# A change to a kernel

A Trainium2 kernel in Tile. Each change is traced through the code before it is run; then its result is given, and at the end why.

## The inputs

From the reference program:

~~~python
D_MODEL = 1024
BATCH = 1
SEQ = 1024
DEPTH = 2
GRID_W = 64
CTX_LEN = 256
N_MIXERS = 2
EPS = 1e-6
S5_GC = 16
S5_G = D_MODEL // S5_GC
S5_P = 64
MLA_H = 16
MLA_NOPE = 64
MLA_ROPE = 32
MLA_V = 64
MLA_QL = D_MODEL // 2
MLA_KVL = D_MODEL // 4
MLA_QK = MLA_NOPE + MLA_ROPE
ROPE_BASE = 10000.0
Q_BLOCK = 128
FFN_HIDDEN = ((8 * D_MODEL + 3 * 256 - 1) // (3 * 256)) * 256
kernel_name = 'hybrid_s5_mla_adaln_prefix_trunk'
_drawn_inputs = setup_inputs
def setup_inputs(seed: int = 0) -> dict:
    key = jax.random.key(seed)
    ks = iter(jax.random.split(key, 64))
    f32 = jnp.float32
    D = D_MODEL
    NA = (DEPTH + 1) // 2
    NB = DEPTH // 2
    def nrm(shape, scale):
        return jax.random.normal(next(ks), shape, f32) * scale
    n = jnp.arange(S5_P, dtype=f32)
    return {
        'x': nrm((BATCH, SEQ, D), 1.0),
        'c': nrm((BATCH, D), 1.0),
        'ctx': nrm((BATCH, CTX_LEN, D), 1.0),
        'c_ctx': nrm((D,), 1.0),
        'mod_w': nrm((DEPTH, D, 6 * D), 0.5 * D ** -0.5),
        'mod_b': nrm((DEPTH, 6 * D), 0.02),
        'norm_mix': 1.0 + nrm((DEPTH, D), 0.02),
        'norm_ffn': 1.0 + nrm((DEPTH, D), 0.02),
        'ffn_w_in': nrm((DEPTH, D, 2 * FFN_HIDDEN), D ** -0.5),
        'ffn_w_out': nrm((DEPTH, FFN_HIDDEN, D), FFN_HIDDEN ** -0.5),
        's5_w_in': nrm((NA, D, D), D ** -0.5),
        's5_A_re': -0.5 + nrm((NA, 2, S5_G, S5_P), 0.01),
        's5_A_im': math.pi * n + nrm((NA, 2, S5_G, S5_P), 0.01),
        's5_log_step': jax.random.uniform(next(ks), (NA, 2, S5_G), f32, math.log(1e-3), math.log(1e-1)),
        's5_B_re': nrm((NA, 2, S5_G, S5_P, S5_GC), (2 * S5_GC) ** -0.5),
        's5_B_im': nrm((NA, 2, S5_G, S5_P, S5_GC), (2 * S5_GC) ** -0.5),
        's5_C_re': nrm((NA, 2, S5_G, S5_GC, S5_P), S5_P ** -0.5),
        's5_C_im': nrm((NA, 2, S5_G, S5_GC, S5_P), S5_P ** -0.5),
        's5_D': nrm((NA, D), 1.0),
        's5_w_glu': nrm((NA, D, 2 * D), D ** -0.5),
        's5_w_out': nrm((NA, D, D), D ** -0.5),
        'mla_w_in': nrm((NB, D, MLA_QL + MLA_KVL + MLA_ROPE), D ** -0.5),
        'mla_q_a_norm': 1.0 + nrm((NB, MLA_QL), 0.02),
        'mla_kv_a_norm': 1.0 + nrm((NB, MLA_KVL), 0.02),
        'mla_w_q_b': nrm((NB, MLA_QL, MLA_H * MLA_QK), MLA_QL ** -0.5),
        'mla_w_kv_b': nrm((NB, MLA_KVL, MLA_H * (MLA_NOPE + MLA_V)), MLA_KVL ** -0.5),
        'mla_q_norm': 1.0 + nrm((NB, MLA_QK), 0.02),
        'mla_k_norm': 1.0 + nrm((NB, MLA_QK), 0.02),
        'mla_w_o': nrm((NB, MLA_H * MLA_V, D), (MLA_H * MLA_V) ** -0.5),
    }
def setup_inputs(seed=0):
    import zlib
    import numpy as np
    out = dict(_drawn_inputs(seed))
    spreads = {}
    factors = {'ctx': 7.948,
     'c_ctx': 3.31,
     'norm_mix': 8.0,
     'norm_ffn': 6.52,
     's5_A_re': 8.0,
     's5_A_im': 3.028,
     's5_log_step': 3.649,
     's5_B_re': 4.44,
     's5_B_im': 4.391,
     's5_C_re': 4.298,
     's5_C_im': 4.118,
     'mla_q_a_norm': 8.0,
     'mla_kv_a_norm': 8.0,
     'mla_w_q_b': 2.831,
     'mla_q_norm': 8.0,
     'mla_k_norm': 8.0}
    for name, (base, spread) in spreads.items():
        noise = np.random.default_rng([zlib.crc32(name.encode()), seed]).standard_normal(out[name].shape)
        drawn = base * np.exp(spread * noise) if base else spread * noise
        out[name] = __import__('jax').numpy.asarray(drawn.astype(out[name].dtype))
    for name, factor in factors.items():
        out[name] = (out[name] * factor).astype(out[name].dtype)
    return out
~~~

## The kernel

This version passes the check below. Parts that the changes do not touch are left out, as marked.

~~~python
import math
import numpy as np
import concourse.bass as bass
import concourse.tile as tile
from concourse import mybir
F32 = mybir.dt.float32
F32R = mybir.dt.float32r
I32 = mybir.dt.int32
AF = mybir.ActivationFunctionType
ALU = mybir.AluOpType
AX = mybir.AxisListType
PSUM = bass.MemoryType.PSUM
DRAM = bass.MemoryType.DRAM
D = 1024
SEQ = 1024
CTX = 256
TB = 8
JC = CTX // TB
JL = SEQ // TB
J = JC + JL
TOK = CTX + SEQ
HID = 2816
NH = HID // 128
G = 64
P = 64
C16 = 16
HEADS = 16
QK = 96
EPS = 1e-6
GRID_W = 64
ROPE = 32
ROPE_BASE = 10000.0
MAGIC = 12582912.0
TWO_PI_DOWN = 6.283185
# ... lines 35 to 38 left out
SCALE = QK ** -0.5
def _units(w):
    k, n = w.shape
    return np.ascontiguousarray(
        w.reshape(k // 128, 128, n // 128, 128).transpose(2, 1, 0, 3)).reshape(n // 128, 128, k)
def _swap_index():
    i = np.arange(ROPE).reshape(2, 2, ROPE // 4)
    return i[:, ::-1].reshape(-1)
def _rope_rows():
    half = ROPE // 2
    n = np.arange(SEQ)
    row = (n // GRID_W).astype(np.float32)
    col = (n % GRID_W).astype(np.float32)
    inv = np.float32(ROPE_BASE) ** (-np.arange(0, half, 2, dtype=np.float32) / np.float32(half))
    ang = np.stack([row[:, None] * inv, col[:, None] * inv], axis=1).astype(np.float32)
    cos, sin = np.cos(ang), np.sin(ang)
    c = np.stack([cos, cos], axis=2).reshape(SEQ, ROPE).T
    s = np.stack([-sin, sin], axis=2).reshape(SEQ, ROPE).T
    order = (8 * np.arange(JL)[None, :] + np.arange(TB)[:, None]).reshape(-1)
    return c[:, order].astype(np.float32), s[:, order].astype(np.float32)
# ... lines 59 to 114 left out
    def twice(u, v):
        return np.concatenate([u, v]).reshape(128, -1)
# ... lines 117 to 136 left out
    kv = a["mla_w_kv_b"][0].reshape(CTX, HEADS, 128)
# ... lines 138 to 150 left out
def trunk(tc, I, out, dbg=None):
# ... lines 152 to 155 left out
        def __init__(self, e):
            self.e = e
        def __getattr__(self, n):
            f = getattr(self.e, n)
            def call(*a, **k):
                r = f(*a, **k)
                if pinned:
                    tc.keep_in_program_order(r)
                return r
            return call
    V, S, Q, T, D_ = (Engine(e) for e in (nc.vector, nc.scalar, nc.gpsimd, nc.tensor, nc.sync))
    dma = D_.dma_start
    def mul(o, a, b, e=V):
        e.tensor_tensor(o, a, b, op=ALU.mult)
    def add(o, a, b, e=V):
        e.tensor_tensor(o, a, b, op=ALU.add)
    def sub(o, a, b, e=V):
        e.tensor_tensor(o, a, b, op=ALU.subtract)
    def ts(o, a, s1, s2, o0, o1, e=V):
        e.tensor_scalar(o, a, s1, s2, op0=o0, op1=o1)
    def copy(o, a):
        S.activation(o, a, AF.Copy)
    def split(h, l, x):
        S.activation(h, x, AF.Copy)
        V.tensor_tensor(l, x, h.bitcast(F32), op=ALU.subtract)
    def split_in(h, l, e):
        l32 = l.bitcast(F32)
        copy(h, l32)
        sub(l, l32, h.bitcast(F32), e)
    opened = []
    def pool(name, bufs=1, side="left", space=None):
        kw = {} if space is None else {"space": space}
        cm = tc.tile_pool(name=name, bufs=bufs, side=side, reuse_waits="tile", **kw)
        p = cm.__enter__()
        opened.append((p, cm))
        return p
    def close(*ps):
        for p in ps:
            i = [k for k, (q, _) in enumerate(opened) if q is p][0]
            opened.pop(i)[1].__exit__(None, None, None)
    def finish():
        for p in [q for q, _ in reversed(opened)]:
            close(p)
        dcm.__exit__(None, None, None)
    cp = pool("root")
    wp = pool("w", 3)
    dcm = tc.tile_pool(name="dr", bufs=1, space=DRAM)
    dp = dcm.__enter__()
    pp = None
    def psA():
        return pp.tile([128, 2, 512], F32, name="psA", tag="psA", bufs=2)
    def psB(n=4):
        return pp.tile([128, 512], F32, name="psB", tag="psB", bufs=n)
    def load_w(ap, n):
        raw = wp.tile([128, 1024], F32, name="wr", tag="wr")
        h = wp.tile([128, 1024], F32R, name="wh", tag="wh")
        l = wp.tile([128, 1024], F32R, name="wl", tag="wl")
        dma(raw[:, :n * 128], ap)
        split(h[:, :n * 128], l[:, :n * 128], raw[:, :n * 128])
        return h, l
    def weights(specs):
        raws = []
        def ahead(k):
            while len(raws) < min(k, len(specs)):
                ap, n = specs[len(raws)]
                raws.append(wp.tile([128, 1024], F32, name="wr", tag="wr"))
                dma(raws[-1][:, :n * 128], ap)
        def get(i=[0]):
            ahead(i[0] + 3)
            raw, n = raws[i[0]], specs[i[0]][1]
            i[0] += 1
            h = wp.tile([128, 1024], F32R, name="wh", tag="wh")
            l = wp.tile([128, 1024], F32R, name="wl", tag="wl")
            split(h[:, :n * 128], l[:, :n * 128], raw[:, :n * 128])
            return h, l
        ahead(2)
        return get
    def mm3(outs, w, xs, nk, ks=None):
        h, l = w
        for k in range(nk) if ks is None else ks:
            wk = slice(k * 128, k * 128 + 128)
            for i, (ww, part) in enumerate(((l, 0), (h, 1), (h, 0))):
                for n, o in enumerate(outs):
                    T.matmul(o, ww[:, wk], xs(k, n)[part],
                             start=(k == 0 and i == 0), stop=(k == nk - 1 and i == 2))
    def const(name, w, p=cp):
        t = p.tile([128, w], F32, name=name)
        dma(t, I[name])
        return t
    ident = const("ident", 128)
# ... lines 246 to 249 left out
    gm = const("gm", 9)
    rsel = const("rsel", 4)
    eps = cp.tile([128, 1], F32, name="eps")
    V.memset(eps, EPS)
    hpi = cp.tile([128, 1], F32, name="hpi")
    V.memset(hpi, math.pi / 2)
    magic = cp.tile([128, 1], F32, name="magic")
    V.memset(magic, MAGIC)
    modv = [cp.tile([128, 48, 2], F32, name=f"mod{l}") for l in range(2)]
    amul = cp.tile([128, 4, 8, 2], F32, name="amul")
    def mod_bias(l, i0, i1):
        add(modv[l][:, i0:i1, :], modv[l][:, i0:i1, :],
            modb[:, l * 48 + i0:l * 48 + i1, None].to_broadcast([128, i1 - i0, 2]))
    def mod_gain(l, half):
        i = (1 if half == 0 else 4) * 8
        n = 2 * l + half
        V.scalar_tensor_tensor(amul[:, n], modv[l][:, i:i + 8, :], 1.0,
                               gn[:, n * 8:n * 8 + 8, None].to_broadcast([128, 8, 2]),
                               op0=ALU.add, op1=ALU.mult)
    def mshift(l, half, ft, v):
        return modv[l][:, (0 if half == 0 else 24) + ft, v:v + 1]
    def mgate(l, half, ft, v):
        return modv[l][:, (16 if half == 0 else 40) + ft, v:v + 1]
    def square(o, x):
        S.activation(o, x, AF.Square)
    def rstd_of(p, acc, dim, ncol, nsub, pst, r=None):
        pt = pst()
        w = ncol // nsub
        for n in range(nsub):
            T.matmul(pt[:, n, :w], ones, acc[:, n * w:n * w + w], start=True, stop=True)
        if r is None:
            r = p.tile([128, 640], F32, name="rst", tag="nr", bufs=1)[:, :ncol]
        S.activation(acc.rearrange("p (n w) -> p n w", n=nsub), pt[:, :nsub, :w], AF.Sqrt,
                     bias=eps, scale=1.0 / dim)
        V.reciprocal(r, acc)
        return r
    def modnorm(p, xs, ncol, nsub, ranges, l, half, outs, pst, nb=3, spare=None):
        acc = spare[0] if spare else p.tile([128, ncol], F32, name="acc", tag="nacc", bufs=1)
        for f in range(8):
            if f == 0:
                square(acc, xs[0])
            else:
                sq = spare[f] if spare else p.tile([128, ncol], F32, name="sq", tag="ns", bufs=nb)
# ... lines 293 to 298 left out
        for ft in range(8):
            t = xs[ft] if spare else p.tile([128, ncol], F32, name="nt", tag="ns", bufs=nb)
# ... lines 301 to 306 left out
            yield
    def step(g, n=1):
        for _ in range(n):
            if g is not None:
                next(g, None)
    def mixed(t):
        return t.rearrange("p (t j) -> p t j", j=J)
    R0 = ((lambda t: mixed(t)[:, :, 0:JC], 1), (lambda t: mixed(t)[:, :, JC:J], 0))
    RL = ((lambda t: t, 0),)
    def hl_of(tiles, w):
        return lambda k, n: (tiles[k][:, 0, n * w:n * w + w], tiles[k][:, 1, n * w:n * w + w])
    ubd = [dp.tile([TB, C16, 8, J], F32, name=f"ub{f}") for f in range(8)]
    ybd = [dp.tile([128, TOK], F32, name=f"yb{f}") for f in range(8)]
    ktd = [dp.tile([4, 32, 240], F32, name=f"kd{f}") for f in range(16)]
    xld = dp.tile([128, 8, SEQ], F32, name="xld")
    qd = dp.tile([HEADS, 2, 128, 512], F32, name="qd")
    kd = dp.tile([HEADS, 128, TOK], F32, name="kdr")
    vd = dp.tile([HEADS, 128, 10, 64], F32, name="vd")
    rkd = dp.tile([8, 10, 2, 128], F32, name="rkd")
    rsd = dp.tile([HEADS, SEQ], F32, name="rsd")
    od = dp.tile([HEADS, 2, 128, 512], F32, name="od")
# ... lines 328 to 330 left out
    GD = 2 * G
    r8 = sl.tile([128, GD], F32, name="r8")
    f8 = sp.tile([128, GD], F32, name="f8")
    bp = [sp.tile([128, TB, GD], F32, name=n) for n in ("bpr", "bpi")]
    cpw = [sp.tile([128, TB, GD], F32, name=n) for n in ("cpr", "cpi")]
    bb1 = sp.tile([128, GD + 1, C16], F32, name="bb1")
    bb2 = sp.tile([128, GD, C16], F32, name="bb2")
    sg = const("sg", 3, sp)
    def frac(o, y, n):
        ts(n, y, MAGIC, MAGIC, ALU.add, ALU.subtract)
        sub(o, y, n)
    def trig(c, s, f, a, scale=TWO_PI_DOWN):
        S.activation(a, f, AF.Abs)
        S.activation(s, f, AF.Sin, scale=scale)
        S.activation(c, a, AF.Sin, scale=-TWO_PI_DOWN, bias=hpi)
    def mod_first(st):
        cT = st.tile([128, 8, 2], F32, name="cT")
        dma(cT.rearrange("p a b -> p (a b)"), I["cT"])
        S.activation(cT, cT, AF.Silu)
        m2 = st.tile([128, 512], F32, name="m2")
        Q.memset(m2, 0.0)
        pts = [psB() for _ in range(4)]
        for k in range(8):
            mw = st.tile([128, 2048], F32, name="mw", bufs=3)
# ... lines 355 to 360 left out
        pt = psB()
# ... lines 362 to 367 left out
    def discretise(st):
        W = GD
        def small(name, dt=F32):
            return st.tile([128, W], dt, name=name)
# ... lines 372 to 377 left out
        def tanh_exp(o, x):
            S.activation(t1, x, AF.Tanh, scale=0.5)
            ts(t2, t1, -1.0, 1.0, ALU.mult, ALU.add)
            V.reciprocal(t2, t2)
            ts(t1, t1, 1.0, 1.0, ALU.mult, ALU.add)
            mul(o, t1, t2)
# ... lines 384 to 403 left out
        pr = st.tile([128, 9, W], F32, name="pr")
        pi = st.tile([128, 9, W], F32, name="pi")
# ... lines 406 to 416 left out
        m1 = st.tile([128, 8, W], F32, name="m1")
        m3_ = st.tile([128, 8, W], F32, name="m3")
# ... lines 419 to 429 left out
        def by_d(t, d):
            return t.rearrange("p t (r d) -> p t r d", d=2)[:, :, :, d]
# ... lines 432 to 458 left out
        for g0 in range(0, GD, gh):
            b1 = st.tile([128, gh, C16], F32, name="b1")
            b2 = st.tile([128, gh, C16], F32, name="b2")
            tb = st.tile([128, gh, C16], F32, name="tb")
# ... lines 463 to 475 left out
    def load_x(p, c):
        x = p.tile([128, 8, 640], F32, name="xc", bufs=1)
        for f in range(0, 8, 2):
            dma(x[:, f:f + 2], I["xT"][:, f:f + 2, c * 640:c * 640 + 640])
        return x
    def w_in_norm(p, xc):
        acc = p.tile([128, 640], F32, name="acc", tag="nacc", bufs=1)
        square(acc, xc[:, 0])
        for f in range(1, 8):
            sq = p.tile([128, 640], F32, name="sq", tag="ns", bufs=3)
            square(sq, xc[:, f])
            add(acc, acc, sq, (V, Q)[f % 2])
        yield
        r = rstd_of(p, acc, D, 640, 2, psA)
        for f in range(8):
            mul(xc[:, f], xc[:, f], r, (V, Q)[f % 2])
        yield
    def w_in_mod(xc, f):
        t = xc[:, f]
        for view, v in R0:
            ts(view(t), view(t), amul[:, 0, f, v:v + 1], mshift(0, 0, f, v), ALU.mult, ALU.add)
    def w_in_split(xc, f):
        o = hp.tile([128, 2, 640], F32R, name="h")
        split(o[:, 0], o[:, 1], xc[:, f])
        return o
    def w_in_mm(c, h, beside):
        for m in range(8):
            w = load_w(I["swi"][m], 8)
            pt = psA()
            mm3([pt[:, 0, :320], pt[:, 1, :320]], w, hl_of(h, 320), 8)
            ut = hp.tile([128, 640], F32, name="ut", bufs=2)
            copy(ut.rearrange("p (n w) -> p n w", n=2), pt[:, :, :320])
            for t in range(4):
                dma(ubd[m][4 * c + t].rearrange("c g j -> g c j"), ut[:, t * J:t * J + J])
            beside(m)
# ... lines 511 to 525 left out
    def beside(m):
        step(g)
        if m == 3:
            for f in range(8):
                w_in_mod(x, f)
# ... lines 531 to 542 left out
    def load_c(q):
        c = ge.tile([128, 2, 8, C16], F32, name="cc", bufs=3)
        dma(c.rearrange("p a b c -> p a (b c)"), I["c12"][q])
        coef[q] = c
    def sign_c(q):
        c = coef[q]
        S.activation(c[:, 0], c[:, 0], AF.Copy, scale=sg[:, 1:2])
    sh = [128, 4, TB, C16]
    def stack_a(k):
        k0 = 4 * k
        c = coef[k // 2][:, :, 4 * (k % 2):4 * (k % 2) + 4]
        def pw(t):
            return t.rearrange("p t g -> p g t")[:, k0:k0 + 4, :, None].to_broadcast(sh)
        def cf(t):
            return t[:, :, None, :].to_broadcast(sh)
        def one(name, p_, x1, x2, op, e, p, nb):
            u = ge.tile(sh, F32, name="su", tag="su" + name, bufs=1)
            a = p.tile(sh, F32, name=name, tag=name, bufs=nb)
            mul(a, pw(p_[0]), cf(x1), e)
            mul(u, pw(p_[1]), cf(x2), e)
            e.tensor_tensor(a, a, u, op=op)
            return a.rearrange("p g t c -> p g (t c)")
        bs = one("sb", bp, bb1[:, k0:k0 + 4], bb2[:, k0:k0 + 4], ALU.add, Q, ge, 2)
        cs = one("sc", cpw, c[:, 0], c[:, 1], ALU.subtract, V, gp, 7)
        cw = gp.tile([128, 4, 128], F32, name="cw", bufs=7)
# ... lines 568 to 570 left out
    def stack_b(k):
# ... lines 572 to 576 left out
        pt = psB()
        for s in range(4):
            T.transpose(pt[:, s * 128:s * 128 + 128], bs[:, s], ident)
        bt = gp.tile([128, 4, 192], F32, name="bt", bufs=4)
# ... lines 581 to 586 left out
            def b2(d):
                kk = 4 * k + 2 * gi + d
                return bb1[:, kk:kk + 2, :].rearrange("p a b -> p (a b)")
# ... lines 590 to 596 left out
    def lag_out(q):
        kt = gp.tile([128, 240], F32, name="kt", bufs=1)
        copy(kt, pks.pop(q)[:, :240])
        V.scalar_tensor_tensor(kt[:, 112:128], dmask, dk[:, q:q + 1], kt[:, 112:128], op0=ALU.mult, op1=ALU.add)
        dma(ktd[q].rearrange("s c k -> (s c) k"), kt)
    def lag_in(q):
        mt = gp.tile([128, 4, 128], F32, name="mt", bufs=3)
        for t in range(TB):
            dma(mt[16 * t:16 * t + 16],
                ktd[q][:, 0:16, 16 * (7 - t):16 * (7 - t) + 128].rearrange("g c k -> c g k"))
        mts[q] = mt
    def load_u(ft):
        ug = gp.tile([128, 8, J], F32, name="ug")
        dma(ug, ubd[ft].rearrange("t c g j -> (t c) g j"))
        return ug
    ugs, gys, tab, tys = {}, {}, {}, {}
    NPC, NW, NGY = 2, 2, 2
    sh4 = [128, 4, J]
    def tables_a(n):
        ty = wp.tile([128, 1024], F32, name="ty", tag="wr")[:, :4 * J].rearrange("p (a b) -> p a b", a=4)
        tn = wp.tile([128, 1024], F32, name="tn", tag="wh")[:, :4 * J].rearrange("p (a b) -> p a b", a=4)
        for i in range(4):
            S.activation(ty[:, i], idx[:, (i % 2) * J:(i % 2) * J + J], AF.Copy, scale=f8[:, 4 * n + i:4 * n + i + 1])
        S.activation(tn, ty, AF.Identity, bias=magic)
        tys[n] = ty, tn
    def tables_b(n):
        ty, tn = tys[n]
        V.scalar_tensor_tensor(ty, tn, MAGIC, ty, op0=ALU.subtract, op1=ALU.subtract)
    def tables_c(n):
        ty, tn = tys.pop(n)
        tcs = gp.tile(sh4, F32, name="tcs", bufs=4)
        tsn = gp.tile(sh4, F32, name="tsn", bufs=4)
        trig(tcs, tsn, ty, tn, sg[:, 2:3])
        tab[n] = tcs, tsn
# ... lines 631 to 650 left out
    def in_products(n):
        bt, ug = stb[n][0], ugs[n // 4]
        va = []
        for sw in range(2):
            v = psA()
            for i in range(4):
                T.matmul(v[:, i // 2, (i % 2) * J:(i % 2) * J + J], bt[:, i, 64 * sw:64 * sw + 128],
                         ug[:, (2 * n + i // 2) % 8], start=True, stop=True)
            va.append(v)
        return va
    def in_turn(n, va):
        pq = []
        for v, t, nm in zip(va, tab[n], ("pc", "pq")):
            p_ = gt.tile(sh4, F32, name=nm, tag=nm, bufs=NPC)
            mul(p_.rearrange("p (g d) j -> p g (d j)", g=2), v[:, :, :2 * J],
                t.rearrange("p (g d) j -> p g (d j)", g=2))
            pq.append(p_)
        return pq
    def in_sum(pq):
        w = gt.tile([128, 4, J + 1], F32, name="ww", bufs=NW)
        add(w[:, :, :J], pq[0], pq[1], Q)
        copy(w[:, 1::2, J:J + 1], w[:, 1::2, 0:1])
        z = wp.tile([128, 1024], F32, name="zz", tag="wl")[:, :4 * J].rearrange("p (a b) -> p a b", a=4)
        Q.memset(z[:, 0::2, 0:1], 0.0)
        Q.memset(z[:, 1::2, JC - 1:JC], 0.0)
        return w, z
    def scans(n, w, z):
        def scan(o, x_, i, init):
            m_ = o.shape[-1]
            V.tensor_tensor_scan(o, r8[:, 4 * n + i:4 * n + i + 1].to_broadcast([128, m_]), x_,
                                 init, op0=ALU.mult, op1=ALU.add)
        for i in (1, 3):
            scan(z[:, i, 0:JC - 1][:, ::-1], w[:, i, 1:JC][:, ::-1], i, 0.0)
        for i in (0, 2):
            scan(z[:, i, 1:J], w[:, i, 0:J - 1], i, 0.0)
        for i in (1, 3):
            scan(z[:, i, JC:J][:, ::-1], w[:, i, JC + 1:J + 1][:, ::-1], i, z[:, i, 0:1])
    def turn_back(n, z):
        qc = gt.tile(sh4, F32, name="qc", bufs=2)
        qs = gt.tile(sh4, F32, name="qs", bufs=2)
        mul(qc, z, tab[n][0])
        mul(qs, z, tab[n][1])
        return qc, qs
    def out_products(n, rot):
        _, cs, cw = stb.pop(n)
        ug, mt = ugs[n // 4], mts[n // 2]
        py = psB()
        for gi in range(2):
            o = py[:, gi * J:gi * J + J]
            T.matmul(o, mt[:, (2 * n + gi) % 4], ug[:, (2 * n + gi) % 8], start=True, stop=False)
            for d in range(2):
                for i in range(2):
                    T.matmul(o, (cs, cw)[i][:, 2 * gi + d], rot[i][:, 2 * gi + d],
                             start=False, stop=d == 1 and i == 1)
        return py
    def out_copy(n, py):
        f = n // 4
        if n % 4 == 0:
            gys[f] = gt.tile([128, 8, J], F32, name="gy", bufs=NGY)
        gl = (2 * n) % 8
        copy(gys[f][:, gl:gl + 2], py[:, :2 * J].rearrange("p (g j) -> p g j", g=2))
    def store_y(f_):
        dst = ybd[f_].rearrange("(g c) (t j) -> t c g j", g=8, t=TB)
        for t in range(TB):
            dma(dst[t], gys[f_][16 * t:16 * t + 16])
# ... lines 716 to 764 left out
    def tA():
        return hA.tile([128, 2, 640], F32R, name="ha", tag="ha")
    def raw_y(c, ft):
        o = tA()
        dma(o[:, 1].bitcast(F32), ybd[ft][:, 640 * c:640 * c + 640])
        return o
# ... lines 771 to 775 left out
    x = xp.tile([128, 8, TOK], F32, name="x")
    hB = pool("hB", 9)
    s0 = pool("s0")
    sbc = s0.tile([128, 2, 1024], F32, name="sbc")
    def mod_row(l, i, vecs=(0, 1)):
        w = wp.tile([128, 1024], F32, name="wr", tag="wr")
        dma(w, I["mt0"][i - 16] if l == 0 else I["mt1"][i])
        for v in vecs:
            scr = s0.tile([128, 1024], F32, name="scr", tag="scr", bufs=1)
            V.scalar_tensor_tensor(scr, w, 1.0, sbc[:, v, :], op0=ALU.mult, op1=ALU.mult,
                                   accum_out=modv[l][:, i, v:v + 1])
    def tB():
        return hB.tile([128, 2, 640], F32R, name="hb", tag="hb")
    def norm0(p, c, l, half, h, new, spare=None):
        def outs(ft):
            h.append(new())
            return h[-1]
        return modnorm(p, [x[:, f, c * 640:c * 640 + 640] for f in range(8)], 640, 2, R0, l, half, outs, psA, 3, spare)
    def resid0(m, pv, c0, half):
        for n in range(2):
            for v, js in ((1, slice(0, JC)), (0, slice(JC, J))):
                xv = mixed(x[:, m, c0 + n * 320:c0 + n * 320 + 320])[:, :, js]
                V.scalar_tensor_tensor(xv, mixed(pv[:, n])[:, :, js], mgate(0, half, m, v), xv,
                                       op0=ALU.mult, op1=ALU.add)
    def halves(t):
        return t.rearrange("p (n w) -> p n w", n=2)
    def gelu_y(o):
        y = s0.tile([128, 640], F32, name="gy", tag="gy", bufs=2)
        S.activation(y, o[:, 1].bitcast(F32), AF.Gelu_apprx_tanh)
        split(o[:, 0], o[:, 1], y)
    def load_gy(c, out_):
        for ft in range(8):
            o = raw_y(c, ft)
            gelu_y(o)
            out_.append(o)
            yield
# ... lines 812 to 815 left out
    for c in range(2):
        av = []
        for m in range(8):
# ... lines 819 to 825 left out
            sg = s0.tile([128, 2, 320], F32, name="sg", tag="sg", bufs=2)
# ... lines 827 to 852 left out
        for m in range(8):
            wt = load_w(I["swo"][m], 8)
            pt = psA()
            mm3([pt[:, 0, :320], pt[:, 1, :320]], wt, hl_of(av, 320), 8)
            step(bg, rate)
            resid0(m, pt[:, :, :320], c * 640, 0)
    if dbg.get("stop") == 2:
        dma(dbg["x"], x)
        return finish()
    GROUPS = (5, 5, 6, 6)
    def ffn(p, new, l, h, nsub, w, resid_to, pst, extra=lambda i: None, bg=None):
        def hidden(i):
            pts = []
            for m in (i, NH + i):
                wt = load_w(I[f"fi{l}"][m], 8)
                pt = pst()
                mm3([pt[:, n, :w] for n in range(nsub)], wt, hl_of(h, w), 8)
                pts.append(pt[:, :nsub, :w])
            sg = p.tile([128, nsub, w], F32, name="sg", tag="sg", bufs=2)
            S.activation(sg, pts[0], AF.Silu)
            mul(sg, pts[1], sg)
            o = new()
            split(o[:, 0].rearrange("p (n w) -> p n w", n=nsub),
                  o[:, 1].rearrange("p (n w) -> p n w", n=nsub), sg)
            extra(i)
            return o
        def project(i0, tiles):
            n_ = len(tiles)
            last = i0 + n_ == NH
            for m in range(8):
                wt = load_w(I[f"fo{l}"][m][:, i0 * 128:(i0 + n_) * 128], n_)
                pt = pst()
                mm3([pt[:, n, :w] for n in range(nsub)], wt, hl_of(tiles, w), n_)
                if last:
                    step(bg)
                resid_to(m, pt[:, :nsub, :w], last)
        i0 = 0
        pend = None
        for gsz in GROUPS:
# ... lines 892 to 894 left out
            for i in range(1, gsz):
                tiles.append(hidden(i0 + i))
                if i0 + gsz == NH:
                    step(bg)
            pend = (i0, tiles)
            i0 += gsz
        project(*pend)
        step(bg, 13)
    h1, h2, h3 = [], [], []
    def extra0(i):
        mod_row(1, i, (0, 1) if i < 16 else (0,))
        if i == 15:
            mod_bias(1, 0, 16)
            mod_gain(1, 0)
    def extra1(i):
        for k in (22 + 2 * i, 23 + 2 * i):
            if k < 48:
                mod_row(1, k, (0,))
        if i == 13:
            add(modv[1][:, 16:48, 0], modv[1][:, 16:48, 0], modb[:, 64:96])
            V.scalar_tensor_tensor(amul[:, 3, :, 0], modv[1][:, 32:40, 0], 1.0, gn[:, 24:32],
                                   op0=ALU.add, op1=ALU.mult)
    def resid_ffn0(c):
        def f(m, pv, last):
            resid0(m, pv, c * 640, 1)
            if last and c == 1:
                dma(xld[:, m].rearrange("p (t j) -> p t j", t=TB), mixed(x[:, m])[:, :, JC:J])
        return f
    ffn(s0, tB, 0, h, 2, 320, resid_ffn0(0), psA, extra0, norm0(s0, 1, 0, 1, h1, tA))
    ffn(s0, tB, 0, h1, 2, 320, resid_ffn0(1), psA, extra1, norm0(s0, 0, 1, 0, h2, tA))
    close(s0, hB)
    if dbg.get("stop") == 3:
        dma(dbg["x"], x)
        return finish()
    scq = cp.tile([128, HEADS, 8], F32, name="scq")
    nsc = cp.tile([128, HEADS, 8], F32, name="nsc")
    qa = [pool("qa0"), None]
    krot = qa[0].tile([128, TOK], F32, name="krot")
    pess = qa[0].tile([128, 10], F32, name="pess")
    ckn, qan = [], []
    def low_tiles(c):
        ckn.append(qa[c].tile([128, 2, 2, 640], F32R, name="ckn"))
        qan.append([qa[c].tile([128, 2, 512], F32R, name=f"qan{k}") for k in range(4)])
    def tM():
        return hm.tile([128, 2, 640], F32R, name="hm")
    low_tiles(0)
    NS = 2
    hm = pool("hm", 8)
    m1 = pool("m1")
    ppe = psB()
    def lat(t):
        return mixed(t)[:, :, JC:J]
    def low_rank(raws, acc, dim, ncol, nsub, g0, pst):
        r = rstd_of(qa[0], acc, dim, ncol, nsub, pst)
        for i, t in enumerate(raws):
            V.scalar_tensor_tensor(acc, t[:, 1].bitcast(F32), gm[:, g0 + i:g0 + i + 1], r,
                                   op0=ALU.mult, op1=ALU.mult)
            copy(t[:, 0], acc)
            sub(t[:, 1], acc, t[:, 0].bitcast(F32), Q)
    def part(c, h, bg, late):
        tk = m1.tile([128, 640], F32, name="tk", bufs=1)
        dma(tk, I["tk"][:, c * 640:c * 640 + 640])
        acc, raws = None, []
        for m in (4, 5, 6, 0, 1, 2, 3):
            wt = load_w(I["wi"][m], 8)
            if m >= 4:
                pt = psA()
                mm3([pt[:, 0, :320], pt[:, 1, :320]], wt, hl_of(h, 320), 8)
                pv, ncol = pt[:, :, :320], 640
            else:
                pt = psB()
                pv = pt.rearrange("p (t j) -> p t j", t=4)
                mm3([pv], wt, lambda k, n: (lat(h[k][:, 0]), lat(h[k][:, 1])), 8)
                pv, ncol = pt, 512
            if late is not None:
                late()
                late = None
            if m == 6:
                sq = m1.tile([128, 640], F32, name="sq", tag="ns", bufs=NS)
                square(halves(sq), pv)
                pk = m1.tile([128, 640], F32, name="pk", tag="ns", bufs=NS)
                V.scalar_tensor_tensor(halves(pk), pv, gm[:, 2:3], halves(tk), op0=ALU.mult, op1=ALU.mult)
                def late(sq=sq, pk=pk, raws=raws, acc=acc):
                    low_rank(raws, acc, 256, 640, 2, 7, psA)
                    for i in range(5):
                        T.matmul(ppe[:, 5 * c + i:5 * c + i + 1], sq[:, i * 128:i * 128 + 128], rsel[:, 3:4],
                                 start=True, stop=True)
                    p2 = psA()
                    for n in range(2):
                        T.matmul(p2[:, n, :320], sel[:, 0:128], pk[:, n * 320:n * 320 + 320], start=True, stop=True)
                    copy(halves(krot[:, c * 640:c * 640 + 640]), p2[:, :, :320])
            else:
                raw = m1.tile([128, 640], F32, name="raw", tag="ns", bufs=NS)[:, :ncol]
                raws.append(ckn[c][:, m - 4] if m >= 4 else qan[c][m])
                rv = halves(raw) if m >= 4 else raw
                copy(rv, pv)
                dma(raws[-1][:, 1].bitcast(F32), raw)
                if m in (4, 0):
                    acc = qa[0].tile([128, 640], F32, name="acc", tag="lacc", bufs=1)[:, :ncol]
                    square(acc, raw)
                else:
                    sq = m1.tile([128, 640], F32, name="sq", tag="ns", bufs=NS)[:, :ncol]
                    square(sq, raw)
                    add(acc, acc, sq, Q)
            if m == 6:
                raws = []
            step(bg, 2)
        return lambda: low_rank(raws, acc, 512, 512, 1, 3, lambda: psB().rearrange("p (n w) -> p n w", n=1))
    late = part(0, h2, norm0(m1, 1, 1, 0, h3, tM, [x[:, f, 0:640] for f in range(8)]), None)
    close(xp, hA)
    kq = pool("kq", 2, "right")
    qa[1] = pool("qa1", 1, "right")
    low_tiles(1)
    late = part(1, h3, None, late)
    close(m1, hm)
    mp = pool("m2")
    tq = const("tq", SEQ, mp)
    kraw = {}
    behind = []
    def later(f):
        if behind:
            behind.pop()()
        if f:
            behind.append(f)
    def newton(r, v, t):
        S.activation(r, v, AF.Sqrt)
        V.reciprocal(r, r)
        mul(t, r, r)
        mul(t, t, v)
        ts(t, t, -0.5, 1.5, ALU.mult, ALU.add)
        mul(r, r, t)
    def big():
        return mp.tile([128, 2560], F32, name="big", tag="big", bufs=2)
    def queries_out(hd, hf, w):
        cs_ = slice(hf * 512, hf * 512 + 512)
        pt = psB()
        mm3([pt], w, lambda k, n: (qan[hf][k][:, 0], qan[hf][k][:, 1]), 4)
        sq = mp.tile([128, 512], F32, name="sq", tag="sq", bufs=3)
        square(sq, pt)
        qf = mp.tile([128, 512], F32, name="qf", bufs=3)
        V.scalar_tensor_tensor(qf, pt, gm[:, 0:1], tq[:, cs_], op0=ALU.mult, op1=ALU.mult)
        dma(qd[hd, hf], qf)
        def small():
            pss = psB()
            for b in range(4):
                T.matmul(pss[:, b:b + 1], sq[:, b * 128:b * 128 + 128], rsel[:, 0:1], start=True, stop=True)
            V.tensor_copy(scq[:, hd, 4 * hf:4 * hf + 4], pss[:, 0:4])
        later(small)
    def keys_in(hp_):
        wt = next_w()
        kr = mp.tile([128, TOK], F32, name="kraw", bufs=4)
        kss = mp.tile([128, 10, 2], F32, name="kss", bufs=3)
        kraw[hp_] = kr, kss
        for c in range(2):
            pt = psA()
            mm3([pt[:, 0, :320], pt[:, 1, :320]], wt,
                lambda k, n: (ckn[c][:, k, 0, n * 320:n * 320 + 320], ckn[c][:, k, 1, n * 320:n * 320 + 320]), 2)
            kc = kr[:, c * 640:c * 640 + 640]
            copy(halves(kc), pt[:, :, :320])
            sq = mp.tile([128, 640], F32, name="sk", tag="sk", bufs=2)
            mul(sq, kc, kc, (Q, V)[c])
            def small(c=c, sq=sq):
                pss = psB()
                for i in range(5):
                    T.matmul(pss[:, 2 * i:2 * i + 2], sq[:, i * 128:i * 128 + 128], rsel[:, 1:3], start=True, stop=True)
                add(kss[:, 5 * c:5 * c + 5], pss[:, :10].rearrange("p (a b) -> p a b", b=2),
                    pess[:, 5 * c:5 * c + 5, None].to_broadcast([128, 5, 2]))
            later(small)
    def values_out(hg):
        wt = next_w()
        vt = big().rearrange("p (h a d) -> p h a d", h=4, a=10)
        for i in range(0, 10, 2):
            pt = psB()
            for n in range(2):
                o = pt[:, n * 256:n * 256 + 256]
                b = (i + n) % 5
                ii = slice(b * 128, b * 128 + 128)
                for k in range(2):
                    ch, cl = (ckn[(i + n) // 5][:, k, j, ii] for j in range(2))
# ... lines 1074 to 1083 left out
    def keys_scale(hp_):
        kss = kraw[hp_][1]
        ts(kss, kss, 1.0 / QK, EPS, ALU.mult, ALU.add)
        kr_ = mp.tile([128, 10, 2], F32, name="kr_", bufs=2)
        kt_ = mp.tile([128, 10, 2], F32, name="kt_", bufs=2)
        newton(kr_, kss, kt_)
        pt = psB()
        T.transpose(pt[0:20, 0:128], kr_.rearrange("p a b -> p (a b)"), ident)
        rt = mp.tile([20, 128], F32, name="rt", bufs=2)
        copy(rt, pt[0:20, 0:128])
        dma(rkd[hp_].rearrange("a h p -> (a h) p"), rt)
        bt = big()
        for half in range(2):
            src = rkd[hp_][:, half]
            bc = bass.AP(tensor=src.tensor, offset=src.offset, ap=[[0, 64]] + [list(a) for a in src.ap])
            dma(bt[64 * half:64 * half + 64, TOK:].rearrange("p (a b) -> p a b", a=10), bc)
        kraw[hp_] += (bt,)
    def keys_out(hp_):
        raw, _, bt = kraw.pop(hp_)
        kn, kr = bt[:, 0:TOK], bt[:, TOK:]
        V.scalar_tensor_tensor(kn, raw, gm[:, 1:2], kr, op0=ALU.mult, op1=ALU.mult)
        mul(kr, krot, kr, Q)
        for half in range(2):
            for lo, t in ((0, kn), (64, kr)):
                dma(kd[2 * hp_ + half, lo:lo + 64], t[64 * half:64 * half + 64])
    def queries_scale(h0, h1):
        v = scq[:, h0:h1]
        ts(v, v, 1.0 / QK, EPS, ALU.mult, ALU.add)
        t = mp.tile([128, h1 - h0, 8], F32, name=f"sct{h0}")
        r = mp.tile([128, h1 - h0, 8], F32, name=f"scr{h0}")
        newton(r, v, t)
        ts(v, r, SCALE, 0.0, ALU.mult, ALU.add)
        ts(nsc[:, h0:h1], r, -SCALE, 0.0, ALU.mult, ALU.add)
    seq = []
    nq, nv = iter(range(1, HEADS)), iter(range(4))
    def seq_q():
        h_ = next(nq, None)
        if h_ is not None:
            seq.extend([("q", h_, 0), ("q", h_, 1)])
    for i in range(8):
        seq.append(("k", i))
        if i == 0:
            seq.append(("q", 0, 1))
        seq_q()
        seq.append(("s", i))
        if i % 2 == 0:
            seq.append(("v", next(nv)))
        else:
            seq_q()
        if i:
            seq.append(("o", i - 1))
    seq.append(("o", 7))
    for _ in range(HEADS):
        seq_q()
    wsrc = {"q": ("wq", 4), "k": ("wk", 2), "v": ("wv", 4)}
    next_w = weights([(I["wq"][0], 4)] + [(I[wsrc[t[0]][0]][t[1]], wsrc[t[0]][1]) for t in seq
                                          if t[0] in "kv" or t[0] == "q" and t[2] == 0])
    w0 = next_w()
    queries_out(0, 0, w0)
    late()
    V.tensor_copy(pess, ppe[:, :10])
    for t in seq:
        if t[0] == "q":
            if t[2] == 0:
                w0 = next_w()
            queries_out(t[1], t[2], w0)
            if t[1:] == (13, 1):
                queries_scale(0, 13)
        elif t[0] == "k":
            keys_in(t[1])
        elif t[0] == "v":
            values_out(t[1])
        elif t[0] == "s":
            keys_scale(t[1])
        else:
            keys_out(t[1])
    later(None)
    queries_scale(13, 16)
    close(mp, *qa)
    close(pp)
    pp = pool("ps2", 2, space=PSUM)
    hA = pool("hA1", 8, "right")
    at = pool("at")
    rs2 = at.tile([128, HEADS, 2, 2, 4], F32, name="rs2")
    kv = {}
    def tA1():
        return hA.tile([128, 2, 512], F32R, name="ha", tag="ha")
    def load_kv(hd):
        kt = kq.tile([128, 2, TOK], F32R, name="kt")
        dma(kt[:, 1].bitcast(F32), kd[hd])
        vt = kq.tile([128, 10, 128], F32R, name="vt")
        vr = kq.tile([128, 10, 64], F32, name="vr", bufs=1)
        dma(vr, vd[hd])
        kv[hd] = kt, vt, vr
    def split_k(hd, i):
        kt = kv[hd][0][:, :, i * 640:i * 640 + 640]
        split_in(kt[:, 0], kt[:, 1], Q)
    def split_v(hd):
        _, vt, vr = kv[hd]
        V.tensor_copy(vt[:, :, 0:64], vr)
        sub(vt[:, :, 64:128], vr, vt[:, :, 0:64].bitcast(F32), Q)
    units = [(hd, hf) for hd in range(HEADS) for hf in range(2)]
    qts = {}
    def load_q(n):
        qt = kq.tile([128, 2, 512], F32R, name="qt")
        dma(qt[:, 1].bitcast(F32), qd[units[n][0], units[n][1]])
        qts[n] = qt
    def split_q(n):
        split_in(qts[n][:, 0], qts[n][:, 1], V)
    open_s = []
    def scores_a(n, b):
        hd, hf = units[n]
        kt, qt = kv[hd][0], qts[n]
        pa = pp.tile([128, 2, 512], F32, name="psS", tag="psS", bufs=2)
        qs = slice(b * 128, b * 128 + 128)
        for j, (qp_, kp_) in enumerate(((1, 0), (0, 1), (0, 0))):
            for o, c0 in ((pa[:, 0], 0), (pa[:, 1], 512)):
                T.matmul(o, qt[:, qp_, qs], kt[:, kp_, c0:c0 + 512], start=j == 0, stop=j == 2)
        flat = pa.rearrange("p a b -> p (a b)")
        mx = at.tile([128, 3], F32, name="mx", bufs=4)
        V.reduce_max(mx[:, 0:1], flat, axis=AX.X)
        open_s.append((n, b, flat, mx))
    def scores_b():
        n, b, flat, mx = open_s.pop()
        hd, hf = units[n]
        kt, qt = kv[hd][0], qts[n]
        i = 4 * hf + b
        pb = pp.tile([128, 256], F32, name="psE", tag="psE", bufs=1)
        qs = slice(b * 128, b * 128 + 128)
        for j, (qp_, kp_) in enumerate(((1, 0), (0, 1), (0, 0))):
            T.matmul(pb, qt[:, qp_, qs], kt[:, kp_, 1024:], start=j == 0, stop=j == 2)
        V.reduce_max(mx[:, 1:2], pb, axis=AX.X)
        V.scalar_tensor_tensor(mx[:, 2:3], mx[:, 0:1], mx[:, 1:2], nsc[:, hd, i:i + 1], op0=ALU.max, op1=ALU.mult)
        sc = scq[:, hd, i:i + 1]
        p = at.tile([128, TOK], F32, name="p", bufs=8)
        S.activation(p[:, 1024:], pb, AF.Exp, bias=mx[:, 2:3], scale=sc, accum_out=rs2[:, hd, hf, 1, b:b + 1])
        S.activation(p[:, :1024], flat, AF.Exp, bias=mx[:, 2:3], scale=sc, accum_out=rs2[:, hd, hf, 0, b:b + 1])
        return p
    def key_tile(ps, k):
        tp = pp.tile([128, 512], F32, name="psT", tag="psT", bufs=2)
        for b in range(4):
            T.transpose(tp[:, b * 128:b * 128 + 128], ps[b][:, k * 128:k * 128 + 128], ident)
        ph_ = at.tile([128, 512], F32R, name="ph", bufs=6)
        pl_ = at.tile([128, 512], F32R, name="pl", bufs=6)
# ... lines 1228 to 1230 left out
        else:
            pf = at.tile([128, 512], F32, name="pf", bufs=3)
# ... lines 1233 to 1237 left out
    def row_sums(n):
        hd, hf = units[n]
        r4 = at.tile([128, 4], F32, name="r4", bufs=2)
        add(r4, rs2[:, hd, hf, 0], rs2[:, hd, hf, 1])
        V.reciprocal(r4, r4)
        pt = pp.tile([128, 512], F32, name="psT", tag="psT", bufs=2)
        T.transpose(pt[0:4, 0:128], r4, ident)
        rt = at.tile([4, 128], F32, name="rt", bufs=2)
        V.tensor_copy(rt, pt[0:4, 0:128])
        dst = rsd[hd:hd + 1, hf * 512:hf * 512 + 512]
        dma(dst.rearrange("a (b p) -> (a b) p", b=4), rt)
        rb = wp.tile([128, 1024], F32, name="rb", tag="wr")
        dma(rb[:, 0:512], dst.to_broadcast([128, 512]))
        rbs[n] = rb
    def pv(n, k, hl_, po=[None]):
        hd, hf = units[n]
        if k == 0:
            po[0] = pp.tile([128, 512], F32, name="psO", tag="psO", bufs=1)
        for part in range(2):
            T.matmul(po[0], kv[hd][1][:, k], hl_[part], start=k == 0 and part == 0, stop=k == 9 and part == 1)
        if k == 9:
            ot = rbs[n][:, 512:]
            mul(ot, po[0], rbs[n][:, 0:512])
            dma(od[hd, hf], ot)
    def heads_in(p, f, c, o, nb=1):
        oa = p.tile([128, 512], F32, name="oa", bufs=nb)
        ob = p.tile([128, 512], F32, name="ob", bufs=nb)
        for hh in range(2):
            dma(oa[64 * hh:64 * hh + 64], od[2 * f + hh, c, 0:64])
            dma(ob[64 * hh:64 * hh + 64], od[2 * f + hh, c, 64:128])
        add(oa, oa, ob, Q)
        copy(o[:, 0], oa)
        sub(o[:, 1], oa, o[:, 0].bitcast(F32), Q)
    NU = len(units)
    LAG = 5
    SCORES_AT = (0, 2, 4, 6)
    DIRECT = (1, 4, 6, 9)
# ... lines 1275 to 1284 left out
    for b in range(4):
        scores_a(0, b)
        cur.append(scores_b())
    row_sums(0)
    pend = []
    for n in range(NU):
        hd, hf = units[n]
# ... lines 1292 to 1325 left out
    x = xp.tile([128, 8, SEQ], F32, name="xl")
    def psN():
        return psB(8).rearrange("p (n w) -> p n w", n=1)
    def tB1():
        return hB.tile([128, 2, 512], F32R, name="hb", tag="hb")
    def norm1(c, h):
        def outs(ft):
            h.append(tA1())
            return h[-1]
        return modnorm(s1, [x[:, f, c * 512:c * 512 + 512] for f in range(8)], 512, 1, RL, 1, 1, outs, psN)
    def resid1(half, c):
        cs_ = slice(c * 512, c * 512 + 512)
        def f(m, pv_, last):
            V.scalar_tensor_tensor(x[:, m, cs_], pv_[:, 0], mgate(1, half, m, 0), x[:, m, cs_],
                                   op0=ALU.mult, op1=ALU.add)
            if half == 1 and last:
                dma(out[:, m, cs_], x[:, m, cs_])
        return f
    next_w = weights([(I["wo"][m], 8) for m in range(8)] * 2)
    def second():
        for f in range(8):
            ot1.append(tB1())
            heads_in(s1, f, 1, ot1[f], 2)
            yield
    h, h1, ot1 = [], [], []
    for c, (ot, bg, rate) in enumerate(((ot0, second(), 1), (ot1, norm1(0, h), 2))):
# ... lines 1352 to 1362 left out
    ffn(s1, tB1, 1, h, 1, 512, resid1(1, 0), psN, bg=norm1(1, h1))
    ffn(s1, tB1, 1, h1, 1, 512, resid1(1, 1), psN)
    finish()
def kernel(**inputs):
# ... lines 1367 to 1371 left out
    I = {n[3:]: nc.dram_tensor(n, v.shape, mybir.dt.from_np(v.dtype), kind="ExternalInput").ap()
         for n, v in arrays.items()}
    out = nc.dram_tensor("out", (128, 8, SEQ), F32, kind="ExternalOutput").ap()
# ... lines 1375 to 1381 left out
~~~

## The check

Each version is built for the chip and then run in the instruction-level simulator with its race detector on. The run must end, and the outputs must be finite and agree with the reference within bounds. A version can fail by a data race, a semaphore race, a deadlock, NaN or inf, wrong values, a read of memory that it has not written, or a refusal by the build. The simulator fills memory that was never written with NaN and refuses most reads of bytes that still belong to an earlier tile. Tile gives a tile its slot at its first write; tiles of one tag take their slots in the order in which the code first writes them, while other ready work may be reordered; a deadlock over slots is found when the kernel is built. The race detector takes semaphore waits and drains, with what follows from them, as order. Queue order serves between TensorE's matmuls and transposes, except in the row-tile case below; on another engine it does not order a compute instruction's write after an earlier compute instruction's read, whatever the distance. It also counts as data races, when nothing orders them, two engines on one PSUM bank and 32-partition quadrant, reads included; two matmuls from different row tiles of one tiling mode into one bank and quadrant; and two Pool instructions in which different Q7 cores both read or both write the same 16 partitions, the cores being counted from each operand's start partition. A wait on an engine's compute instruction covers its earlier compute instructions. Most reads of SBUF or PSUM bytes last written under another tensor's name are refused, padding included.

## Change 1, to the kernel above

~~~diff
--- before.py
+++ after.py
@@ -926,8 +926,8 @@
     if dbg.get("stop") == 3:
         dma(dbg["x"], x)
         return finish()
-    scq = cp.tile([128, HEADS, 8], F32, name="scq")
-    nsc = cp.tile([128, HEADS, 8], F32, name="nsc")
+    scq = cp.tile([128, 8, HEADS], F32, name="scq")
+    nsc = cp.tile([128, 8, HEADS], F32, name="nsc")
     qa = [pool("qa0"), None]
     krot = qa[0].tile([128, TOK], F32, name="krot")
     pess = qa[0].tile([128, 10], F32, name="pess")
@@ -998,7 +998,7 @@
                     add(acc, acc, sq, Q)
             if m == 6:
                 raws = []
-            step(bg, 2)
+            step(bg, 5 if m in (4, 5) else 2)
         return lambda: low_rank(raws, acc, 512, 512, 1, 3, lambda: psB().rearrange("p (n w) -> p n w", n=1))
     late = part(0, h2, norm0(m1, 1, 1, 0, h3, tM, [x[:, f, 0:640] for f in range(8)]), None)
     close(xp, hA)
@@ -1025,20 +1025,29 @@
         mul(r, r, t)
     def big():
         return mp.tile([128, 2560], F32, name="big", tag="big", bufs=2)
-    def queries_out(hd, hf, w):
-        cs_ = slice(hf * 512, hf * 512 + 512)
-        pt = psB()
-        mm3([pt], w, lambda k, n: (qan[hf][k][:, 0], qan[hf][k][:, 1]), 4)
-        sq = mp.tile([128, 512], F32, name="sq", tag="sq", bufs=3)
+    qsel = mp.tile([128, 31], F32R, name="qsel")
+    qs0 = mp.tile([128, 31], F32, name="qs0")
+    V.memset(qs0, 0.0)
+    V.tensor_copy(qs0[:, 15:16], rsel[:, 0:1])
+    V.tensor_copy(qsel, qs0)
+    qacc = []
+    def queries_out(hd, w, first, last):
+        pt = psA()
+        mm3([pt[:, 0], pt[:, 1]], w, lambda k, n: (qan[n][k][:, 0], qan[n][k][:, 1]), 4)
+        sq = wp.tile([128, 2, 512], F32, name="sq", tag="wr")
         square(sq, pt)
-        qf = mp.tile([128, 512], F32, name="qf", bufs=3)
-        V.scalar_tensor_tensor(qf, pt, gm[:, 0:1], tq[:, cs_], op0=ALU.mult, op1=ALU.mult)
-        dma(qd[hd, hf], qf)
+        qf = mp.tile([128, 2, 512], F32, name="qf", bufs=2)
+        V.scalar_tensor_tensor(qf, pt, gm[:, 0:1], tq.rearrange("p (n w) -> p n w", n=2), op0=ALU.mult, op1=ALU.mult)
+        dma(qd[hd].rearrange("n p w -> p n w"), qf)
+        sh_ = [wp.tile([128, 2, 512], F32R, name="sq" + t, tag="w" + t) for t in "hl"]
+        split(sh_[0], sh_[1], sq)
         def small():
-            pss = psB()
-            for b in range(4):
-                T.matmul(pss[:, b:b + 1], sq[:, b * 128:b * 128 + 128], rsel[:, 0:1], start=True, stop=True)
-            V.tensor_copy(scq[:, hd, 4 * hf:4 * hf + 4], pss[:, 0:4])
+            if first:
+                qacc[:] = [psB(), psB()]
+            for n in range(2):
+                for i in range(2):
+                    T.matmul(qacc[n][0:16], qsel[:, 15 - hd:31 - hd], sh_[i][:, n],
+                             start=first and i == 0, stop=last and i == 1)
         later(small)
     def keys_in(hp_):
         wt = next_w()
@@ -1107,28 +1116,33 @@
             for lo, t in ((0, kn), (64, kr)):
                 dma(kd[2 * hp_ + half, lo:lo + 64], t[64 * half:64 * half + 64])
     def queries_scale(h0, h1):
-        v = scq[:, h0:h1]
-        ts(v, v, 1.0 / QK, EPS, ALU.mult, ALU.add)
-        t = mp.tile([128, h1 - h0, 8], F32, name=f"sct{h0}")
-        r = mp.tile([128, h1 - h0, 8], F32, name=f"scr{h0}")
+        qss = mp.tile([16, 2, 512], F32, name="qss", bufs=1)
+        for n in range(2):
+            V.tensor_copy(qss[:, n], qacc[n][0:16])
+        pt = psB()
+        for i in range(8):
+            T.transpose(pt[:, 16 * i:16 * i + 16], qss[:, i // 4, 128 * (i % 4):128 * (i % 4) + 128], ident[0:16, 0:16])
+        v = scq[:, :, h0:h1]
+        ts(v, pt[:, :128].rearrange("p (i h) -> p i h", h=16)[:, :, h0:h1], 1.0 / QK, EPS, ALU.mult, ALU.add)
+        t = mp.tile([128, 8, h1 - h0], F32, name=f"sct{h0}")
+        r = mp.tile([128, 8, h1 - h0], F32, name=f"scr{h0}")
         newton(r, v, t)
         ts(v, r, SCALE, 0.0, ALU.mult, ALU.add)
-        ts(nsc[:, h0:h1], r, -SCALE, 0.0, ALU.mult, ALU.add)
+        ts(nsc[:, :, h0:h1], r, -SCALE, 0.0, ALU.mult, ALU.add)
     seq = []
-    nq, nv = iter(range(1, HEADS)), iter(range(4))
+    nq, nv = iter(range(HEADS)), iter(range(4))
     def seq_q():
         h_ = next(nq, None)
         if h_ is not None:
-            seq.extend([("q", h_, 0), ("q", h_, 1)])
+            seq.append(("q", h_))
     for i in range(8):
         seq.append(("k", i))
-        if i == 0:
-            seq.append(("q", 0, 1))
-        seq_q()
+        if i > 1:
+            seq_q()
         seq.append(("s", i))
         if i % 2 == 0:
             seq.append(("v", next(nv)))
-        else:
+        if i > 1:
             seq_q()
         if i:
             seq.append(("o", i - 1))
@@ -1136,18 +1150,11 @@
     for _ in range(HEADS):
         seq_q()
     wsrc = {"q": ("wq", 4), "k": ("wk", 2), "v": ("wv", 4)}
-    next_w = weights([(I["wq"][0], 4)] + [(I[wsrc[t[0]][0]][t[1]], wsrc[t[0]][1]) for t in seq
-                                          if t[0] in "kv" or t[0] == "q" and t[2] == 0])
-    w0 = next_w()
-    queries_out(0, 0, w0)
-    late()
-    V.tensor_copy(pess, ppe[:, :10])
-    for t in seq:
+    next_w = weights([(I[wsrc[t[0]][0]][t[1]], wsrc[t[0]][1]) for t in seq if t[0] in "kvq"])
+    for n, t in enumerate(seq):
         if t[0] == "q":
-            if t[2] == 0:
-                w0 = next_w()
-            queries_out(t[1], t[2], w0)
-            if t[1:] == (13, 1):
+            queries_out(t[1], next_w(), t[1] in (0, 13), t[1] in (12, 15))
+            if t[1] == 13:
                 queries_scale(0, 13)
         elif t[0] == "k":
             keys_in(t[1])
@@ -1157,6 +1164,9 @@
             keys_scale(t[1])
         else:
             keys_out(t[1])
+        if n == 0:
+            late()
+            V.tensor_copy(pess, ppe[:, :10])
     later(None)
     queries_scale(13, 16)
     close(mp, *qa)
@@ -1213,8 +1223,8 @@
         for j, (qp_, kp_) in enumerate(((1, 0), (0, 1), (0, 0))):
             T.matmul(pb, qt[:, qp_, qs], kt[:, kp_, 1024:], start=j == 0, stop=j == 2)
         V.reduce_max(mx[:, 1:2], pb, axis=AX.X)
-        V.scalar_tensor_tensor(mx[:, 2:3], mx[:, 0:1], mx[:, 1:2], nsc[:, hd, i:i + 1], op0=ALU.max, op1=ALU.mult)
-        sc = scq[:, hd, i:i + 1]
+        V.scalar_tensor_tensor(mx[:, 2:3], mx[:, 0:1], mx[:, 1:2], nsc[:, i, hd:hd + 1], op0=ALU.max, op1=ALU.mult)
+        sc = scq[:, i, hd:hd + 1]
         p = at.tile([128, TOK], F32, name="p", bufs=8)
         S.activation(p[:, 1024:], pb, AF.Exp, bias=mx[:, 2:3], scale=sc, accum_out=rs2[:, hd, hf, 1, b:b + 1])
         S.activation(p[:, :1024], flat, AF.Exp, bias=mx[:, 2:3], scale=sc, accum_out=rs2[:, hd, hf, 0, b:b + 1])
~~~

### Trace

1. The hunks, in diff order.
- `scq`, `nsc`: shape goes from [128,16,8] to [128,8,16], 512 B per partition either way.
- `part`: `step(bg, 5 if m in (4, 5) else 2)` advances the background norm faster; it touches `hm`, `psA` and `x`.
- `queries_out`: one call per head, both halves in one `psA` tile. `sq` moves to wp tag `wr` and its split halves to `wh`/`wl`. `qf` becomes [128,2,512] with bufs 2. New `qsel`, `qs0`, and `qacc` (two `psB` banks).
- `queries_scale`: copies `qacc` to `qss`, makes 8 transposes into a `psB`, then `newton`.
- `seq`, `next_w` and the loop: heads 0 to 15 as single entries. The opening `queries_out(0, 0, w0)` is gone; `late()` and the copy into `pess` move to the end of trip `n == 0`.
- `scores_b`: indices become `[:, i, hd:hd + 1]`.

2. Layout. Writers are `scq[:, :, h0:h1]` and `nsc[:, :, h0:h1]`; readers use `[:, i, hd]` with i = 4*hf+b, 0 to 7. `queries_scale` puts transpose i at columns 16*i, taken from `qss[:, i // 4, 128 * (i % 4)...]`, so i = 5 is half 1, block 1, which equals 4*1+1. `pt[:, :128]` viewed as (i h) with h=16 therefore has partition = query, i = block, h = head. The indices agree.

3. Faster stepping in `part(0, ...)`. Can the generator run ahead of data it needs? It reads `x[:, f, 640:1280]` and uses `x[:, f, 0:640]` as scratch. `h2` was produced from columns 0:640 in the preceding `ffn`, whose tail runs `step(bg, 13)`. `hm` has 8 slots for 8 `h3` tiles, which are not consumed until `part(1)`. The trips give 5+5+2*5 = 20 steps against 14 before. Eight output yields fit in either, and `next(g, None)` makes surplus steps harmless. Parts of `modnorm` are left out; the printed lines raise no objection.

4. The one-hot selector. `qsel` is zero except column 15. `qsel[:, 15 - hd:31 - hd]` for hd=0 is columns 15:31, nonzero at output row 0; for hd=13 it is 2:18, nonzero at row 13; for hd=15 it is 0:16, row 15. Each head adds its sum to its own row and zeros elsewhere. `qs0` is memset and given column 15 before `qsel` copies it, so every byte of `qsel` is written. The matmul operands are F32R on both sides, the output is fp32 on 16 partitions, N is 512, one bank.

5. Accumulation across heads. `start` holds at heads 0 and 13 with i == 0, and `stop` at 12 and 15 with i == 1. Each `qacc[n]` owns a whole bank, so no other group's first matmul clears its bits; the Trainium skill's PSUM page states that this clearing spans the whole bank in the quadrants written. Does `queries_scale(0, 13)` read too early or from the wrong tiles? `queries_out(12)` defers small12. By the end of `queries_out(13)`, `later(small13)` or an earlier `later` has run small12, while small13 waits. `qacc` is thus still the 0..12 pair when it is copied. Small13 then makes a new pair. At the end, `later(None)` runs small15 before `queries_scale(13, 16)`. The order is right.

6. PSUM slots. `psA` takes 2*2 banks and `psB` 4. `ppe` holds one `psB` until the copy into `pess`. After that the two `qacc` banks leave two for `pss`, `values_out` and `keys_scale`. In `queries_scale` the copies of `qacc` precede `pt`, and the next pair can reuse the old pair's banks once those copies are done. No cycle shows.

7. Slots in `wp`, three per tag. Call i first issues raw i+2 on `wr`, raws i and i+1 being issued already. `sq` then takes raw i's slot after its split and frees it after `split(sh_[0], sh_[1], sq)`. Raw i+3 can then take it. On `wh`/`wl` two consecutive heads have weight 1 (free after its matmuls), sh1 (until small1), weight 2 and sh2. Small1 is issued after sh2's split, but at most three are live: sh1, weight 2, sh2. That does not close into a cycle.

8. Space in `mp`. Removed: `sq` 3*2048 and the old `qf` 3*2048, 12288 B. Added: `qf` 2*4096, `qss` 4096, `qsel` and `qs0` about 128 each, 12544 B. Growth is about 256 B; the whole total cannot be formed from the printed parts.

9. Operands of the query path. `V.scalar_tensor_tensor(qf, pt, gm[:, 0:1], tq...)` has one PSUM tensor input, one SBUF tensor and an SBUF output, as the VectorE limit of one PSUM tensor input asks. The transpose takes [16,128] with `ident[0:16, 0:16]` and gives [128,16]. Both are legal.

10. The moved `late()` and `pess` copy. Which reads now precede them? `seq` starts with `("k", 0)`, and nothing comes before the loop, so trip n=0 is `keys_in(0)`. `behind` is `[]`.
- c=0: matmuls on `ckn[0]`, then `later(small)`: `behind` is empty, so small0 is only appended.
- c=1: matmuls on `ckn[1]`, then `later(small)`: `behind.pop()()` runs small0 at once, still inside `keys_in(0)`.
- small0 issues `add(kss[:, 5 * c:5 * c + 5], pss..., pess[:, 5 * c:5 * c + 5, None]...)` with c=0, reading `pess[:, 0:5]`.

Only after `keys_in(0)` returns does `if n == 0:` reach `late()` and `V.tensor_copy(pess, ppe[:, :10])`.

11. Could `pess` have another writer? It is created by `pess = qa[0].tile([128, 10], F32, name="pess")`, and the only printed write is that `tensor_copy`. The matmuls in `part` write `ppe`, a different tile in PSUM. In the version before, `queries_out(0, 0, w0)`, `late()` and the copy all stood ahead of the first `keys_in`, so small0 came after the copy. Now small0 is traced before it. Dependencies follow traced order, so the later copy can only be ordered after this read, not before it. small1 (columns 5:10) runs at a subsequent `later`, on or after trip 1, and is safe.

12. Does `late()` itself suffer from the move? It finishes `qan[1]`, first read by `queries_out(0)` in the i=2 block, so it is early enough. `ckn[1]` was finished inside `part(1)` on the trip after m == 6. Only `pess` is exposed.

13. Weighing. Layout, selector, accumulation, slots and operands close. The read of `pess[:, 0:5]` ahead of its only write is certain on every schedule, for head pair 0. The bytes hold nothing written under that name, so the forecast is a refused read of unwritten memory. NaN in `kss` and the keys would be the consequence if the read went through.

Verdict before the run: it reads memory that it has not written, or goes out of bounds (chance of passing: 3 in 100).

### Result

The version read memory that it had not written, or went out of bounds.

~~~text
RuntimeError: Attempt to read data for sbuf tensor pess_16136 (id: 1790) accessed memory that's potentially conflicting with
  - hb_14584 (line 788, 
~~~

## Trying a fix

Steps 10 and 11 found it: `pess_16136` (id 1790) is the tile the early `add` reads. `hb_14584`, which owns line 788, is the earlier tile on those bytes; the message is cut after that line. The copy from `ppe` must precede the loop; `late()` may stay.

~~~diff
--- before.py
+++ after.py
@@ -1152,4 +1152,5 @@
     wsrc = {"q": ("wq", 4), "k": ("wk", 2), "v": ("wv", 4)}
     next_w = weights([(I[wsrc[t[0]][0]][t[1]], wsrc[t[0]][1]) for t in seq if t[0] in "kvq"])
+    V.tensor_copy(pess, ppe[:, :10])
     for n, t in enumerate(seq):
         if t[0] == "q":
@@ -1167,5 +1168,4 @@
         if n == 0:
             late()
-            V.tensor_copy(pess, ppe[:, :10])
     later(None)
     queries_scale(13, 16)
~~~

All ten `ppe` columns are written inside the two `part` calls, so the copy can stand before `keys_in(0)` and every read of `pess` follows it. It frees the `ppe` bank earlier and adds no tile. `late()` still precedes the first read of `qan[1]`. The build had accepted slots and space. What remains is a fault in the new query path that the early stop hid: the F32R selector slices or the accumulation over heads. Chance of passing: 85 in 100.

The patched version read memory that it had not written, or went out of bounds.

~~~text
RuntimeError: Attempt to read data for sbuf tensor kss_16971 (id: 1893) accessed memory that's potentially conflicting with
  - hm_16319 (line 939, 
~~~

### A second try, on top of the first

The first fault is gone: `pess` no longer shows, and another one that it hid stops the run. The message, cut after line 939, names `kss_16971` (id 1893); line 939 belongs to `hm_16319`, the earlier tile on those bytes. `keys_in(0)` runs its c=0 `small` at once but leaves the c=1 `small` in `behind`, so `kss[:, 5:10]` is unwritten. The change put `seq_q()` under `if i > 1:`, so `("s", 0)` follows `("k", 0)` directly and `keys_scale(0)` reads all ten columns. The pair i=1 has the same slip; from i=2 on, the query's `later` runs the key `small` first. The repair must run the deferred `small` before the scale. `later(None)` for those two pairs does it and leaves the order of the other entries alone.

~~~diff
--- before.py
+++ after.py
@@ -1163,4 +1163,6 @@
             values_out(t[1])
         elif t[0] == "s":
+            if t[1] < 2:
+                later(None)
             keys_scale(t[1])
         else:
~~~

After `later(None)` both halves of `kss` are written before `keys_scale` for pairs 0 and 1. The flush only advances one `psB` use, when `qacc` does not yet exist, and leaves the order of `big` tiles unchanged. `behind` is then empty, which `later` accepts. Pairs 2 to 7 have a query between. The head accumulation and its F32R selector have still to prove themselves in values. Chance of passing: 85 in 100.

The patched version passed the check.

The last run confirms that both unwritten reads are gone; the patched version was not run on a chip. The patch cures both faults; the c=1 `small` of pairs 0 and 1 now runs just before their scale, with no query between. The first try was wrong to place what the early stop hid in the new query path: it lay in the key path, through the new order of `seq`. The flush of the second try runs twice, once for each pair, with one `psB` use each time. "Must precede the loop" is too strong: the copy need only precede the c=0 `add`. No other place to mend shows.

## Why change 1 failed

The rule is the stated check's: most reads of memory that the version has not written are refused, and a version fails by one that is. A write traced after the read can only be ordered behind it.

The second fault falls under the same rule, applied to a deferred closure: it has written nothing until it is popped. Before the change a query entry, and so a `later`, stood between `k` and `s` for every pair.

A chip would be harmed: by the code, stale bytes would enter `kss`, and so the key scaling of pairs 0 and 1.

The trace in hindsight. Steps 10 and 11 decided the first fault, and the first result settles the doubt about `pess`.

Step 11, "small1 (columns 5:10) runs at a subsequent `later`, on or after trip 1, and is safe", holds for its read of `pess` but is false for its write of `kss`. Trip 1 is `("s", 0)`, whose `keys_scale(0)` reads all ten columns of `kss` before that closure is popped. The second result shows this read refused.

Step 12, "Only `pess` is exposed", holds for the move of `late()` and the copy, but is false for the change as a whole: the new `seq` exposes `kss[:, 5:10]` too.

Step 13, "NaN in `kss`", is unsupported: the message shows those bytes in conflict with an `hb` tile, so stale data is likely; this was not run.

Step 3 rested partly on left-out `modnorm` lines; the patched version keeps its faster stepping and passed.

To carry over. When a schedule with deferred closures is reordered, run the defer queue by hand over the trips whose order changes: check that each closure's operands are written before it is popped, and that it is popped before its result is read.
